# A change to a kernel

A Trainium2 kernel in Tile for eight cores. Each change is traced through the code before it is run; then its result is given, and at the end why.

## The inputs

From the reference program:

~~~python
D_MODEL = 1024
BATCH = 1
SEQ = 256
DEPTH = 2
D_RNN = D_MODEL
RG_HEADS = 4
RG_BLOCK = D_RNN // RG_HEADS
RG_CONV_WIDTH = 4
RG_C = 8.0
D_CONV = D_MODEL
CONV_KERNEL = 31
D_FF = D_MODEL * 7 // 2
N_EXPERTS = 8
TOP_K = 2
D_FF_EXPERT = D_MODEL * 7 // 2
RMS_EPS = 1e-6
LN_EPS = 1e-5
kernel_name = "hybrid_rglru_conformer_moe_trunk"
_drawn_inputs = setup_float32
def setup_float32(seed: int = 0) -> dict:
    key = jax.random.key(0)
    ks = jax.random.split(key, 32)
    f32 = jnp.float32
    n_even = (DEPTH + 1) // 2
    n_odd = DEPTH // 2
    def nrm(k, shape, fan_in):
        return jax.random.normal(k, shape, f32) * (fan_in ** -0.5)
    def small(k, shape, scale=0.02):
        return jax.random.normal(k, shape, f32) * scale
    u = jax.random.uniform(ks[11], (n_even, D_RNN), f32, minval=0.9, maxval=0.999)
    rec_lambda = jnp.log(u) - jnp.log1p(-u)
    return {
        "x": jax.random.normal(ks[0], (BATCH, SEQ, D_MODEL), f32),
        "norm_mix": 1.0 + small(ks[1], (DEPTH, D_MODEL)),
        "norm_ffn": 1.0 + small(ks[2], (DEPTH, D_MODEL)),
        "norm_out": 1.0 + small(ks[3], (D_MODEL,)),
        "rec_w_in": nrm(ks[4], (n_even, D_MODEL, 2 * D_RNN), D_MODEL),
        "rec_conv_w": nrm(ks[5], (n_even, RG_CONV_WIDTH, D_RNN), RG_CONV_WIDTH),
        "rec_conv_b": small(ks[6], (n_even, D_RNN)),
        "rec_gate_a_w": nrm(ks[7], (n_even, RG_HEADS, RG_BLOCK, RG_BLOCK), RG_BLOCK),
        "rec_gate_a_b": small(ks[8], (n_even, RG_HEADS, RG_BLOCK)),
        "rec_gate_x_w": nrm(ks[9], (n_even, RG_HEADS, RG_BLOCK, RG_BLOCK), RG_BLOCK),
        "rec_gate_x_b": small(ks[10], (n_even, RG_HEADS, RG_BLOCK)),
        "rec_lambda": rec_lambda,
        "rec_w_out": nrm(ks[12], (n_even, D_RNN, D_MODEL), D_RNN),
        "ffn_w_gate_up": nrm(ks[13], (n_even, D_MODEL, 2 * D_FF), D_MODEL),
        "ffn_w_down": nrm(ks[14], (n_even, D_FF, D_MODEL), D_FF),
        "cnv_w_pw1": nrm(ks[15], (n_odd, D_MODEL, 2 * D_CONV), D_MODEL),
        "cnv_b_pw1": small(ks[16], (n_odd, 2 * D_CONV)),
        "cnv_dw_w": nrm(ks[17], (n_odd, CONV_KERNEL, D_CONV), CONV_KERNEL),
        "cnv_dw_b": small(ks[18], (n_odd, D_CONV)),
        "cnv_ln_g": 1.0 + small(ks[19], (n_odd, D_CONV)),
        "cnv_ln_b": small(ks[20], (n_odd, D_CONV)),
        "cnv_w_pw2": nrm(ks[21], (n_odd, D_CONV, D_MODEL), D_CONV),
        "cnv_b_pw2": small(ks[22], (n_odd, D_MODEL)),
        "moe_router": nrm(ks[23], (n_odd, D_MODEL, N_EXPERTS), D_MODEL),
        "moe_w_gate_up": nrm(ks[24], (n_odd, N_EXPERTS, D_MODEL, 2 * D_FF_EXPERT), D_MODEL),
        "moe_w_down": nrm(ks[25], (n_odd, N_EXPERTS, D_FF_EXPERT, D_MODEL), D_FF_EXPERT),
    }
def setup_float32(seed=0):
    import zlib
    import numpy as np
    out = dict(_drawn_inputs(seed))
    spreads = {}
    factors = {'norm_out': 27.07,
     'rec_gate_a_b': 8.0,
     'rec_gate_x_b': 8.0,
     'cnv_ln_b': 2.967,
     'cnv_b_pw1': 3.46,
     'cnv_dw_b': 2.718,
     'cnv_ln_g': 2.818}
    for name, (base, spread) in spreads.items():
        noise = np.random.default_rng([zlib.crc32(name.encode()), seed]).standard_normal(out[name].shape)
        drawn = base * np.exp(spread * noise) if base else spread * noise
        out[name] = __import__('jax').numpy.asarray(drawn.astype(out[name].dtype))
    for name, factor in factors.items():
        out[name] = (out[name] * factor).astype(out[name].dtype)
    return out
def setup_inputs():
    return {k: jnp.asarray(v).astype(jnp.bfloat16) for k, v in setup_float32(0).items()}
~~~

## The kernel

This version passes the check below.

~~~python
import concourse.bass as bass
import concourse.tile as tile
from concourse import mybir, masks
BF = mybir.dt.bfloat16
FH = mybir.dt.float16
F32 = mybir.dt.float32
U32 = mybir.dt.uint32
I32 = mybir.dt.int32
A = mybir.AluOpType
ACT = mybir.ActivationFunctionType
ET = mybir.EngineType
PSUM = bass.MemoryType.PSUM
EIGHT = ("core_a", "core_b", "hbm")
HEAD = ("core_a", "core_b")
GROUPS = [list(range(8))]
P = 128
T = 256
CAP = 128
CAPS = (80, 96, 112, 128)
FE = 3584
RMS_EPS = 1e-6
LN_EPS = 1e-5
def input_shard_spec():
    return {
        "rec_gate_a_w": (None, HEAD, None, "hbm"),
        "rec_gate_x_w": (None, HEAD, None, "hbm"),
        "rec_gate_a_b": (None, HEAD, "hbm"),
        "rec_gate_x_b": (None, HEAD, "hbm"),
        "rec_conv_w": (None, None, HEAD),
        "rec_conv_b": (None, HEAD),
        "rec_lambda": (None, EIGHT),
        "rec_w_out": (None, None, EIGHT),
        "ffn_w_down": (None, EIGHT, None),
        "cnv_dw_w": (None, None, EIGHT),
        "cnv_dw_b": (None, EIGHT),
        "moe_w_gate_up": (None, EIGHT, None, None),
        "moe_w_down": (None, EIGHT, None, None),
    }
def kernel(tc, ins, outs):
    with tc.manual_schedule(engines={ET.PE, ET.DVE, ET.Activation, ET.Pool, ET.SP}):
        body(tc, ins, outs)
def body(tc, ins, outs):
    nc = tc.nc
    out = outs[0]
    V, G, S, PE, SP = nc.vector, nc.gpsimd, nc.scalar, nc.tensor, nc.sync
    def exchange(dst, src, repeat=None, rearrange=None):
        with tc.collective(replica_groups=GROUPS, shared_outs=[dst], sems=1) as cc:
            (recv,) = cc.sems
            inc = cc.remote_dma_broadcast_einops(dst, src, remote_sem=recv, repeat=repeat, rearrange=rearrange)
            cc.wait_inc(recv, inc, acquire=[dst])
    def exchange_stats(dst, src, sdst, ssrc):
        with tc.collective(replica_groups=GROUPS, shared_outs=[dst, sdst], sems=2) as cc:
            r0, r1 = cc.sems
            i0 = cc.remote_dma_broadcast_einops(dst, src, remote_sem=r0, repeat="R p f -> S p R f")
            i1 = cc.remote_dma_broadcast_einops(sdst, ssrc(), remote_sem=r1, repeat="R p f -> S p R f")
            cc.wait_inc(r0, i0, acquire=[dst])
            cc.wait_inc(r1, i1, acquire=[sdst])
    def load(out, in_, after=None):
        d = SP.dma_start(out=out, in_=in_)
        if after is not None:
            tc.add_manual_dep(d.ins, after.ins.name, mybir.DependencyInfo(mybir.DependencyClass.Sync, mybir.DependencyReason.DATA), reason="pace")
        return d
    with (
        tc.tile_pool(name="persist", bufs=1) as pool,
        tc.tile_pool(name="work", bufs=1) as work,
        tc.tile_pool(name="region", bufs=1) as region,
        tc.tile_pool(name="psum", bufs=1, space=PSUM) as psum,
    ):
        def ps(tag, dt=F32, n=512):
            return psum.tile([P, n], dt, name="ps_" + tag, tag=tag)
        def at(offset, shape, dt, name):
            return region.tile(shape, dt, name=name, tag=name, offset=offset)
        def slot(tag, shape, dt, name):
            return work.tile(shape, dt, name=name, tag=tag)
        xs = slot("slot0", [P, 2, 1024], BF, "xs")
        for k in range(2):
            load(xs[:, k, :], ins["x"][0, k * P:(k + 1) * P, :])
        pid = nc.partition_id()
        own = pid % 2
        rown = at(72704, [16, P], BF, "rown")
        rowa = at(72704 + 256, [13, P], BF, "rowa")
        S.dma_start(out=rown[:], in_=ins["norm_mix"].rearrange("l (k p) -> (l k) p", p=P))
        ident = work.tile([P, P], BF, name="ident")
        masks.make_identity(nc, ident[:])
        for i in range(2):
            G.dma_start(out=rowa[4 * i:4 * i + 4, :], in_=ins["rec_conv_w"][0][:, i * P:i * P + P])
        G.dma_start(out=rowa[8:10, :], in_=ins["rec_conv_b"][0].rearrange("(k p) -> k p", p=P))
        G.dma_start(out=rowa[10:11, :], in_=ins["rec_gate_a_b"][0])
        G.dma_start(out=rowa[11:12, :], in_=ins["rec_gate_x_b"][0])
        G.dma_start(out=rowa[12:13, :], in_=ins["rec_lambda"][:, :])
        rowb = at(72704 + 512, [82, P], BF, "rowb")
        w_in = ins["rec_w_in"][0].rearrange("(k p) n -> p k n", p=P)
        wx = at(0, [P, 8, T], BF, "wx")
        load(wx[:], w_in[:, :, bass.ds((pid // 2) * T + 1024, T)])
        wy = at(4096, [P, 8, P], BF, "wy")
        load(wy[:], w_in[:, :, bass.ds(pid * P, P)])
        gw = at(22528, [P, 2, 2, P], BF, "gw")
        for g, nm in enumerate(("rec_gate_a_w", "rec_gate_x_w")):
            load(gw[:, g], ins[nm][0, 0].rearrange("(k p) n -> p k n", p=P))
        xo = at(23552, [P, 2, P], BF, "xo")
        load(xo[:], ins["x"][0].rearrange("(k p) n -> p k n", p=P)[:, :, bass.ds(pid * P, P)])
        wout = at(20480, [P, 8, P], BF, "wout")
        load(wout[:], ins["rec_w_out"][0].rearrange("(k p) n -> p k n", p=P))
        fgu = at(6144, [P, 8, 7, P], BF, "fgu")
        fsrc = ins["ffn_w_gate_up"][0].rearrange("(k p) n -> p k n", p=P)
        for h in range(2):
            load(fgu[:, :, 3 * h:3 * h + 3, :].rearrange("p k i n -> p k (i n)"), fsrc[:, :, bass.ds(pid * 448 + FE * h, 384)])
        for h in range(2):
            load(fgu[:, :, 6, 64 * h:64 * h + 64], fsrc[:, :, bass.ds(pid * 448 + FE * h + 384, 64)])
        rt = work.tile([P, 8, 8], BF, name="rt")
        load(rt[:], ins["moe_router"][0].rearrange("(k p) e -> p k e", p=P))
        load(rowb[0:2, :], ins["cnv_b_pw1"][0].rearrange("(h n) -> h n", h=2)[:, bass.ds(pid * P, P)])
        fdn = at(40960, [P, 4, 1024], BF, "fdn")
        load(fdn[:, 0:3, :], ins["ffn_w_down"][0, 0:384, :].rearrange("(k p) n -> p k n", p=P))
        onesb = work.tile([P, P], BF, name="onesb")
        V.memset(onesb[:], 1.0)
        onesf = work.tile([P, P], F32, name="onesf")
        V.memset(onesf[:], 1.0)
        pw = ps("f")
        for _ in range(11):
            PE.matmul(pw[:, 0:P], lhsT=onesb[:], rhs=onesb[:], start=True, stop=True)
        mhalf = work.tile([P, 2], F32, name="mhalf")
        V.memset(mhalf[:], -0.5)
        identh = work.tile([P, P], FH, name="identh")
        V.tensor_copy(identh[:], ident[:])
        identf = work.tile([P, P], F32, name="identf")
        V.tensor_copy(identf[:], ident[:])
        ident4 = at(24064, [P, P], BF, "ident4")
        V.tensor_scalar(ident4[:], ident[:], 4.0, None, A.mult)
        upper = work.tile([P, P], BF, name="upper")
        G.affine_select(out=upper[:], in_=onesb[:], pattern=[[1, P]], compare_op=A.is_gt, fill=0.0, base=0, channel_multiplier=-1)
        iota = work.tile([P, CAP], FH, name="iota")
        G.iota(iota[:], [[1, CAP]], base=0, channel_multiplier=0, allow_small_or_imprecise_dtypes=True)
        G.dma_start(out=rowb[2:33, :], in_=ins["cnv_dw_w"][0])
        G.dma_start(out=rowb[33:34, :], in_=ins["cnv_dw_b"][:, :])
        G.dma_start(out=rowb[34:50, :], in_=ins["norm_ffn"].rearrange("l (k p) -> (l k) p", p=P))
        for i, nm in enumerate(("cnv_ln_g", "cnv_ln_b", "cnv_b_pw2")):
            G.dma_start(out=rowb[50 + 8 * i:58 + 8 * i, :], in_=ins[nm][0].rearrange("(k p) -> k p", p=P))
        limits = work.tile([1, 4], F32, name="limits")
        for i, c in enumerate(CAPS):
            V.memset(limits[:, i:i + 1], float(c))
        invh = work.tile([P, P], FH, name="invh")
        V.memset(invh[:], 1.0 / 1024)
        invb = work.tile([P, P], BF, name="invb")
        V.memset(invb[:], 1.0 / 1024)
        fill = work.tile([P, T], BF, name="fill")
        V.memset(fill[:], 0.5)
        def warm(n, src=None, tag="f"):
            pw = ps(tag)
            src = fill[:] if src is None else src
            for _ in range(n):
                PE.matmul(pw[:, 0:T], lhsT=onesb[:] if src.dtype == BF else identh[:], rhs=src, start=True, stop=True)
        def rstd(dst, src, n, eps):
            V.tensor_scalar(dst, src, 1.0 / n, eps, A.mult, A.add)
            np_, w = dst.shape
            G.tensor_tensor(dst, dst, mhalf[:np_, :w], A.pow)
        def spread(r2, name, o=None):
            dd = slot("dd", [P, 2, P], F32, "dd")
            pb = ps("m")
            for t in range(2):
                V.tensor_scalar(dd[:, t, :], identf[:], r2[:, t:t + 1], None, A.mult)
            for t in range(2):
                PE.matmul(pb[:, t * P:t * P + P], lhsT=onesf[:], rhs=dd[:, t, :], start=True, stop=True)
            if o is None:
                return pb
            rb = at(o, [P, T], F32, "rb" + name)
            S.copy(rb[:], pb[:, 0:T])
            return rb
        veca = work.tile([P, 29], F32, name="veca")
        pv = ps("y0", BF, 1024)
        ss = work.tile([P, 2], F32, name="ss")
        rs = work.tile([P, 2], F32, name="rs")
        col = work.tile([P, 12], F32, name="col")
        junk = slot("slot4", [P, 2, 1024], BF, "junk")
        for t in range(2):
            S.activation(junk[:, t, :], xs[:, t, :], ACT.Square, accum_out=ss[:, t:t + 1])
        xT = slot("slot3", [P, 8, T], FH, "xT")
        pxs = [ps("g", BF, 1024), ps("u", BF, 1024)]
        for t in range(2):
            for k in range(8):
                PE.transpose(pxs[k // 4][:, (k % 4) * T + t * P:(k % 4) * T + t * P + P], xs[:, t, k * P:k * P + P], ident[:])
            if t == 0:
                PE.transpose(pv[:, 0:16], rown[:], ident[:16, :16])
                V.tensor_copy(veca[:, 13:29], pv[:, 0:16])
                for _ in range(4):
                    PE.matmul(pw[:, 0:P], lhsT=onesb[:], rhs=onesb[:], start=True, stop=True)
        pv1 = ps("y1", BF, 1024)
        PE.transpose(pv1[:, 0:13], rowa[:], ident[:13, :13])
        def gain(k):
            src = pxs[k // 4][:, (k % 4) * T:(k % 4) * T + T]
            if k % 3 == 2:
                S.activation(xT[:, k, :], src, ACT.Copy, scale=veca[:, 13 + k:14 + k])
            else:
                V.tensor_scalar(xT[:, k, :], src, veca[:, 13 + k:14 + k], None, A.mult)
        for k in range(8):
            gain(k)
            if k == 1:
                rstd(rs[:], ss[:], 1024, RMS_EPS)
        V.tensor_copy(veca[:, 0:13], pv1[:, 0:13])
        V.scalar_tensor_tensor(col[:, 0:1], veca[:, 12:13], -1.0, veca[:, 12:13], A.mult, A.min)
        dgr = at(38912, [P, 8, P], BF, "dgr")
        for i in range(4, 8):
            G.tensor_scalar(dgr[:, i, :], ident[:], veca[:, i:i + 1], None, A.mult)
        px0, px1, py = ps("g2"), ps("u2"), ps("y1")
        warm(2)
        for k in range(8):
            PE.matmul(px0[:, 0:T], lhsT=wx[:, k, 0:P], rhs=xT[:, k, :], start=(k == 0), stop=(k == 7))
            PE.matmul(px1[:, 0:T], lhsT=wx[:, k, P:T], rhs=xT[:, k, :], start=(k == 0), stop=(k == 7))
        rb0 = spread(rs, "x")
        for k in range(8):
            PE.matmul(py[:, 0:T], lhsT=wy[:, k, :], rhs=xT[:, k, :], start=(k == 0), stop=(k == 7))
        for i in range(4):
            V.tensor_scalar(dgr[:, i, :], ident[:], veca[:, i:i + 1], None, A.mult)
        xpad = at(24576, [P, 2, T + 3], FH, "xpad")
        V.memset(xpad[:, :, 0:3], 0.0)
        rbs = at(65536, [P, T], F32, "rbs")
        S.copy(rbs[:], rb0[:, 0:T])
        S.activation(col[:, 1:2], col[:, 0:1], ACT.Exp)
        S.activation(col[:, 2:3], col[:, 1:2], ACT.Ln, bias=1.0)
        S.activation(col[:, 11:12], col[:, 0:1], ACT.Exp)
        V.tensor_tensor(xpad[:, 0, 3:], px0[:, 0:T], rbs[:], A.mult)
        V.tensor_tensor(xpad[:, 1, 3:], px1[:, 0:T], rbs[:], A.mult)
        V.tensor_scalar(col[:, 3:4], veca[:, 12:13], -1.0, 0.0, A.mult, A.max)
        V.tensor_scalar(col[:, 8:10], veca[:, 10:12], 0.5, None, A.mult)
        yv = at(27680, [P, T], F32, "yv")
        V.tensor_tensor(yv[:], py[:, 0:T], rbs[:], A.mult)
        y2 = at(28704, [P, T], F32, "y2")
        pc = [ps("g"), ps("y0")]
        for h in range(2):
            for j in range(4):
                PE.matmul(pc[h][:, 0:T], lhsT=dgr[:, 4 * h + j, :], rhs=xpad[:, h, j:j + T], start=(j == 0), stop=(j == 3))
        xc = at(25632, [P, 2, T], FH, "xc")
        V.tensor_scalar(xc[:, 0, :], pc[0][:, 0:T], veca[:, 8:9], None, A.add)
        S.activation(xc[:, 1, :], pc[1][:, 0:T], ACT.Identity, bias=veca[:, 9:10])
        S.activation(y2[:], yv[:], ACT.Square)
        pgr, pgi = ps("u"), ps("g2")
        for g, dst in ((0, pgr), (1, pgi)):
            for k in range(2):
                PE.matmul(dst[:, 0:T], lhsT=gw[:, g, k, :], rhs=xc[:, k, :], start=(k == 0), stop=(k == 1))
        V.tensor_tensor(col[:, 4:5], col[:, 2:3], col[:, 3:4], A.add)
        V.tensor_scalar(col[:, 6:7], col[:, 4:5], -8.0, None, A.mult)
        V.tensor_scalar(y2[:], y2[:], 0.044715, 1.0, A.mult, A.add)
        V.tensor_tensor(y2[:], y2[:], yv[:], A.mult)
        ty = at(29728, [P, T], F32, "ty")
        tr = at(30752, [P, 2, T], F32, "tr")
        S.activation(tr[:, 0, :], pgr[:, 0:T], ACT.Tanh, scale=0.5, bias=col[:, 8:9])
        a2 = at(33824, [P, T], F32, "a2")
        S.activation(a2[:], tr[:, 0, :], ACT.Exp, scale=col[:, 6:7], bias=col[:, 6:7])
        S.activation(tr[:, 1, :], pgi[:, 0:T], ACT.Tanh, scale=0.5, bias=col[:, 9:10])
        S.activation(ty[:], y2[:], ACT.Tanh, scale=0.7978845608028654)
        xcf = at(26656, [P, T], F32, "xcf")
        V.tensor_copy(xcf[:], xc[:, bass.ds(own, 1), :].rearrange("p o t -> p (o t)"))
        u = at(35872, [P, T], F32, "u")
        V.scalar_tensor_tensor(u[:], tr[:, 1, :], 1.0, xcf[:], A.add, A.mult)
        ge2 = at(37920, [P, T], F32, "ge2")
        V.scalar_tensor_tensor(ge2[:], ty[:], 1.0, yv[:], A.add, A.mult)
        mu = at(34848, [P, T], F32, "mu")
        S.activation(mu[:], a2[:], ACT.Sqrt, scale=-1.0, bias=1.0)
        av = at(32800, [P, T], F32, "av")
        S.activation(av[:], a2[:], ACT.Sqrt)
        V.tensor_tensor(u[:], u[:], mu[:], A.mult)
        hs = at(36896, [P, T], F32, "hs")
        V.tensor_tensor_scan(hs[:], av[:], u[:], 0.0, A.mult, A.add)
        yh = at(64512, [P, T], FH, "yh")
        V.tensor_tensor(yh[:], hs[:], ge2[:], A.mult)
        S.activation(col[:, 7:8], col[:, 0:1], ACT.Silu)
        yg = slot("slot2", [P, 8, T], FH, "yg")
        exchange(yg[:], yh[:], repeat="R p f -> S p R f")
        vecb = work.tile([P, 74], F32, name="vecb")
        pv2 = ps("m", BF, 1024)
        warm(20)
        PE.transpose(pv2[:, 0:74], rowb[0:74, :], ident[:74, :74])
        V.tensor_copy(vecb[:], pv2[:, 0:74])
        hg = work.tile([P, 1], F32, name="hg")
        V.tensor_scalar(hg[:], vecb[:, 1:2], 0.5, None, A.mult)
        dgc = at(49152, [P, 31, P], BF, "dgc")
        def taps(a, b):
            for j in range(a, b):
                m = V.tensor_scalar(dgc[:, j, :], ident[:], vecb[:, 2 + j:3 + j], 0.5, A.mult, A.mult)
            return m
        m_p1 = taps(0, 3)
        taps(3, 11)
        wh = work.tile([P, 7], F32, name="wh")
        V.tensor_scalar(wh[:], vecb[:, 26:33], 0.5, None, A.mult)
        warm(12, yh[:])
        ph = ps("m")
        for t in range(2):
            PE.matmul(ph[:, t * P:t * P + P], lhsT=xo[:, t, :], rhs=ident4[:], start=(t == 0), stop=False)
        for k in range(8):
            PE.matmul(ph[:, 0:T], lhsT=wout[:, k, :], rhs=yg[:, k, :], start=False, stop=(k == 7))
        h1b = at(65536 + 6720, [P, T], FH, "h1b")
        S.activation(h1b[:], ph[:, 0:T], ACT.Copy, scale=0.25)
        h1g = slot("slot0", [P, 8, T], FH, "h1g")
        sg1 = work.tile([P, 8, 2], F32, name="sg1")
        sg2 = work.tile([P, 8, 2], F32, name="sg2")
        pace = []
        def token_squares(src, name):
            def make():
                sq = at(66560 if name == "1" else 67584, [P, T], BF, "sq" + name)
                S.activation(sq[:], src, ACT.Square)
                pst = ps("y0")
                for t in range(2):
                    PE.matmul(pst[:, t:t + 1], lhsT=sq[:, t * P:t * P + P], rhs=onesb[:, 0:1], start=True, stop=True)
                st = work.tile([P, 2], F32, name="st" + name)
                pace.append(V.tensor_copy(st[:], pst[:, 0:2]))
                return st[:]
            return make
        exchange_stats(h1g[:], h1b[:], sg1[:], token_squares(h1b[:], "1"))
        pw1 = at(57344, [P, 2, 8, P], BF, "pw1")
        psrc = ins["cnv_w_pw1"][0].rearrange("(k p) n -> p k n", p=P)
        load(pw1[:, 0], psrc[:, :, bass.ds(pid * P, P)], after=m_p1)
        load(pw1[:, 1], psrc[:, :, bass.ds(pid * P + 1024, P)])
        taps(11, 24)
        warm(14, h1b[:])
        def token_rstd(sg, name):
            r2 = work.tile([P, 2], F32, name="r2" + name)
            V.tensor_reduce(r2[:], sg[:].rearrange("p r t -> p t r"), mybir.AxisListType.X, A.add)
            rstd(r2[:], r2[:], 1024, RMS_EPS)
            return r2
        hn = slot("slot3", [P, 8, T], FH, "hn")
        for k in range(8):
            V.tensor_scalar(hn[:, k, :], h1g[:, k, :], vecb[:, 34 + k:35 + k], None, A.mult)
        r1 = token_rstd(sg1, "a")
        gsrc = ins["moe_w_gate_up"][0, 0].rearrange("(k p) (h n) -> p k h n", p=P, h=2)
        dsrc = ins["moe_w_down"][0, 0].rearrange("(k p) n -> p k n", p=P)
        gu = [None] * 7
        wd = [None] * 7
        bulk = []
        for b in range(7):
            bulk += [("g", b, 0, 0), ("g", b, 1, 0), ("g", b, 0, 1), ("g", b, 1, 1)]
            if b:
                bulk += [("d", b - 1, 0, 0), ("d", b - 1, 0, 1)]
        bulk += [("d", 6, 0, 0), ("d", 6, 0, 1)]
        def load_bulk(n, after=None):
            for _ in range(n):
                kind, b, h, q = bulk.pop(0)
                if kind == "g":
                    if gu[b] is None:
                        gu[b] = pool.tile([P, 8, 2, 512], BF, name="gu%d" % b) if b < 6 else at(0, [P, 8, 2, 512], BF, "gu6")
                    load(gu[b][:, 4 * q:4 * q + 4, h, :], gsrc[:, 4 * q:4 * q + 4, h, b * 512:b * 512 + 512], after)
                else:
                    if wd[b] is None:
                        wd[b] = at((24576, 32768, 40960, 49152, 57344, 65536, 16384)[b], [P, 4, 1024], BF, "wd%d" % b)
                    load(wd[b][:, 2 * q:2 * q + 2, :], dsrc[:, 4 * b + 2 * q:4 * b + 2 * q + 2, :], after)
                after = None
        load(fdn[0:64, 3, :], ins["ffn_w_down"][0, 384:448, :], after=pace[0])
        g4 = at(22528, [4, 2, T], BF, "g4")
        load(g4[:, 0, :], ins["norm_ffn"][1].rearrange("(j f) -> j f", j=4))
        load(g4[:, 1, :], ins["norm_out"].rearrange("(j f) -> j f", j=4))
        load_bulk(8)
        pf = [ps("g"), ps("g2"), ps("u"), ps("u2")]
        for i in range(4):
            for k in range(8):
                if i < 3:
                    for h in range(2):
                        PE.matmul(pf[i][:, h * T:h * T + T], lhsT=fgu[:, k, 3 * h + i, :], rhs=hn[:, k, :],
                                  start=(k == 0 and h == 0), stop=(k == 7 and h == 1))
                else:
                    PE.matmul(pf[3][:, 0:T], lhsT=fgu[:, k, 6, :], rhs=hn[:, k, :], start=(k == 0), stop=(k == 7))
            if i == 0:
                rb1 = spread(r1, "a", 65536)
        actf = at(61440, [P, 4, T], FH, "actf")
        gs = slot("slot5", [P, 4, T], F32, "gs")
        us = slot("slot2", [P, 4, T], F32, "us")
        for i in range(4):
            m = P if i < 3 else 64
            V.tensor_tensor(gs[0:m, i, :], pf[i][0:m, 0:T], rb1[0:m, :], A.mult)
            S.activation(gs[0:m, i, :], gs[0:m, i, :], ACT.Silu)
            usl = pf[i][:, T:2 * T] if i < 3 else pf[3][64:P, 0:T]
            V.tensor_tensor(us[0:m, i, :], usl, rb1[P - m:P, :], A.mult)
            V.tensor_tensor(actf[0:m, i, :], us[0:m, i, :], gs[0:m, i, :], A.mult)
        part = slot("slot4", [P, 8, T], FH, "part")
        pd = [ps("y0"), ps("y1"), ps("g"), ps("g2"), ps("u")]
        def fdown(bk, i):
            m = P if i < 3 else 64
            w = 2 if bk < 3 else 1
            for c in range(w):
                ch = 2 * bk + c if bk < 4 else 7
                PE.matmul(pd[bk][:, c * T:c * T + T], lhsT=fdn[0:m, i, ch * P:ch * P + P], rhs=actf[0:m, i, :],
                          start=(i == 0 and c == 0), stop=(i == 3 and c == w - 1))
        for i in range(3):
            fdown(0, i)
            fdown(1, i)
        fdown(0, 3)
        fdown(1, 3)
        for i in range(4):
            fdown(2, i)
        for i in range(4):
            fdown(3, i)
            fdown(4, i)
        for bk in range(3):
            o = part[:, 2 * bk:2 * bk + 2, :].rearrange("p a b -> p (a b)")
            if bk == 1:
                V.tensor_copy(o, pd[bk][:])
            else:
                S.copy(o, pd[bk][:])
        m_p3 = V.tensor_copy(part[:, 6, :], pd[3][:, 0:T])
        S.copy(part[:, 7, :], pd[4][:, 0:T])
        prt = slot("slot1", [P, 8, T], FH, "prt")
        exchange(prt[:], part[:], rearrange="R p S f -> S p R f")
        s4 = at(70208, [4, 4, 32], BF, "s4")
        V.tensor_copy(s4[:], ident[0:4, 0:4].unsqueeze(2).to_broadcast([4, 4, 32]))
        pgg = ps("y0")
        PE.matmul(pgg[:], lhsT=s4[:].rearrange("p a b -> p (a b)"), rhs=g4[:].rearrange("p a b -> p (a b)"), start=True, stop=True)
        gfo = work.tile([P, 2, T], BF, name="gfo")
        S.copy(gfo[:].rearrange("p a b -> p (a b)"), pgg[:])
        blk = work.tile([P, P], F32, name="blk")
        for j in range(4):
            V.tensor_scalar(blk[:, 32 * j:32 * j + 32], identf[:, 0:32], 1.0 / 1024, None, A.mult)
            for i in range(1, 4):
                V.scalar_tensor_tensor(blk[:, 32 * j:32 * j + 32], identf[:, 32 * i:32 * i + 32], 1.0 / 1024,
                                       blk[:, 32 * j:32 * j + 32], A.mult, A.add)
        warm(16, part[:, 6, :])
        ph2 = ps("m")
        PE.matmul(ph2[:, 0:T], lhsT=identh[:], rhs=h1b[:], start=True, stop=False)
        for k in range(8):
            PE.matmul(ph2[:, 0:T], lhsT=identh[:], rhs=prt[:, k, :], start=False, stop=(k == 7))
        h2b = at(65536 + 7232, [P, T], FH, "h2b")
        V.tensor_copy(h2b[:], ph2[:, 0:T])
        h2g = slot("slot2", [P, 8, T], FH, "h2g")
        exchange_stats(h2g[:], h2b[:], sg2[:], token_squares(ph2[:, 0:T], "2"))
        load_bulk(1, after=m_p3)
        warm(13, h2b[:])
        hn2 = slot("slot3", [P, 8, T], FH, "hn2")
        r2 = token_rstd(sg2, "b")
        for k in range(8):
            V.tensor_scalar(hn2[:, k, :], h2g[:, k, :], veca[:, 21 + k:22 + k], None, A.mult)
        pw2 = at(0, [P, 8, 1024], BF, "pw2")
        w2src = ins["cnv_w_pw2"][0].rearrange("(k p) n -> p k n", p=P)
        for h in range(2):
            load(pw2[:, 4 * h:4 * h + 4, :], w2src[:, 4 * h:4 * h + 4, :], after=pace[1])
        load_bulk(2)
        pvg, pvv = ps("g"), ps("u")
        for k in range(8):
            PE.matmul(pvg[:, 0:T], lhsT=pw1[:, 1, k, :], rhs=hn2[:, k, :], start=(k == 0), stop=(k == 7))
        def pvv_part(ks):
            for k in ks:
                PE.matmul(pvv[:, 0:T], lhsT=pw1[:, 0, k, :], rhs=hn2[:, k, :], start=(k == 0), stop=(k == 7))
        pvv_part(range(0, 3))
        rb2 = spread(r2, "b", 66560 + 2048)
        pvv_part(range(3, 8))
        warm(8)
        tg = at(66560, [P, T], F32, "tg")
        V.tensor_tensor(tg[:], pvg[:, 0:T], rb2[:], A.mult)
        S.activation(tg[:], tg[:], ACT.Tanh, scale=0.5, bias=hg[:])
        tv = slot("slot1", [P, T], F32, "tv")
        V.tensor_tensor(tv[:], pvv[:, 0:T], rb2[:], A.mult)
        V.tensor_scalar(tv[:], tv[:], vecb[:, 0:1], None, A.add)
        up = at(65536 + 4096, [P, 30 + T], FH, "up")
        V.memset(up[:, 0:30], 0.0)
        V.scalar_tensor_tensor(up[:, 30:], tg[:], 1.0, tv[:], A.add, A.mult)
        pcv = ps("m")
        for j in range(24):
            PE.matmul(pcv[:, 0:T], lhsT=dgc[:, j, :], rhs=up[:, j:j + T], start=(j == 0), stop=False)
        cacc = at(67584, [P, T], FH, "cacc")
        V.tensor_scalar(cacc[:], up[:, 24:24 + T], wh[:, 0:1], None, A.mult)
        for j in range(25, 31):
            V.scalar_tensor_tensor(cacc[:], up[:, j:j + T], wh[:, j - 24:j - 23], cacc[:], A.mult, A.add)
        PE.matmul(pcv[:, 0:T], lhsT=identh[:], rhs=cacc[:], start=False, stop=True)
        uc = at(65024, [P, T], FH, "uc")
        S.activation(uc[:], pcv[:, 0:T], ACT.Identity, bias=vecb[:, 33:34])
        ut = work.tile([P, 8, 32], FH, name="ut")
        exchange(ut[:], uc[:].rearrange("p (s t) -> p s t", s=8), rearrange="R p S f -> S p R f")
        h2o = work.tile([P, 8, 32], FH, name="h2o")
        m_p5 = V.tensor_copy(h2o[:], h2g[:, :, bass.ds(pid * 32, 32)])
        V.tensor_tensor(h2o[:], h2o[:], vecb[:, 66:74].unsqueeze(2).to_broadcast([P, 8, 32]), A.add)
        S.activation(col[:, 8:9], col[:, 11:12], ACT.Sqrt)
        warm(9, uc[:])
        load_bulk(5, after=m_p5)
        pl, pq = ps("g"), ps("u")
        for k in range(8):
            PE.matmul(pl[:, 0:32], lhsT=invh[:], rhs=ut[:, k, :], start=(k == 0), stop=(k == 7))
        un = at(65536 + 5696, [P, 8, 32], F32, "un")
        V.tensor_tensor(un[:], ut[:], pl[:, 0:32].unsqueeze(1).to_broadcast([P, 8, 32]), A.subtract)
        usq = at(65536 + 4672, [P, 8, 32], BF, "usq")
        S.activation(usq[:], un[:], ACT.Square)
        ug = slot("slot1", [P, 8, 32], F32, "ug")
        V.tensor_tensor(ug[:], un[:], vecb[:, 50:58].unsqueeze(2).to_broadcast([P, 8, 32]), A.mult)
        warm(8)
        for k in range(8):
            PE.matmul(pq[:, 0:32], lhsT=invb[:], rhs=usq[:, k, :], start=(k == 0), stop=(k == 7))
        vr = work.tile([P, 2, 32], F32, name="vr")
        V.tensor_scalar(vr[:, 0, :], pq[:, 0:32], 1.0, LN_EPS, A.mult, A.add)
        S.activation(vr[:, 0, :], vr[:, 0, :], ACT.Sqrt)
        S.activation(col[:, 9:10], col[:, 0:1], ACT.Silu)
        V.reciprocal(vr[:, 1, :], vr[:, 0, :])
        V.tensor_tensor(ug[:], ug[:], vr[:, 1, :].unsqueeze(1).to_broadcast([P, 8, 32]), A.mult)
        V.tensor_tensor(ug[:], ug[:], vecb[:, 58:66].unsqueeze(2).to_broadcast([P, 8, 32]), A.add)
        sl = work.tile([P, 8, 32], FH, name="sl")
        S.activation(sl[:], ug[:], ACT.Silu)
        warm(14)
        p3 = ps("g2")
        for k in range(8):
            for j in range(4):
                PE.matmul(p3[32 * j:32 * j + 32, 0:T], lhsT=sl[:, k, :], rhs=pw2[:, k, j * T:j * T + T], start=(k == 0), stop=False)
        for k in range(8):
            j, o = k // 2, (k % 2) * P
            PE.matmul(p3[32 * j:32 * j + 32, o:o + P], lhsT=h2o[:, k, :], rhs=identh[:], start=False, stop=(k % 2 == 1))
        s3 = work.tile([P, 2], F32, name="s3")
        jk = slot("dd", [P, T], F32, "jk")
        def row_rstd(src, o, early=None, mid=None):
            S.activation(jk[:], src, ACT.Square, accum_out=s3[:, o:o + 1])
            if early:
                early()
            pr = ps("m")
            PE.matmul(pr[:, 0:1], lhsT=blk[:], rhs=s3[:, o:o + 1], start=True, stop=True)
            r = work.tile([P, 1], F32, name="rr%d" % o)
            if mid:
                mid()
            rstd(r[:], pr[:, 0:1], 1.0, RMS_EPS)
            return r
        hm = work.tile([P, T], FH, name="hm")
        V.tensor_tensor(hm[:], p3[:, 0:T], gfo[:, 0, :], A.mult)
        ha = slot("slot0", [P, 2, 1024], FH, "ha")
        gates = work.tile([32, 9], F32, name="gates")
        ga = work.tile([P, 2, 9], F32, name="ga")
        with tc.collective(replica_groups=GROUPS, shared_outs=[ha[:], ga[:]], sems=2) as cc:
            rh, rg = cc.sems
            inc = 0
            for j in range(4):
                for x in range(2):
                    inc += cc.remote_dma_broadcast_einops(
                        ha[:, x, j * T:j * T + T], hm[32 * j + 16 * x:32 * j + 16 * x + 16, :],
                        remote_sem=rh, repeat="R t f -> S (R t) f")
            ptr = ps("u", FH, 1024)
            hmT = work.tile([P, 2, P], FH, name="hmT")
            def early():
                for o in range(2):
                    PE.transpose(ptr[:, o * P:o * P + P], hm[:, o * P:o * P + P], identh[:])
            def mid():
                pace.append(V.tensor_copy(hmT[:], ptr[:, 0:2 * P].rearrange("p (a b) -> p a b", a=2)))
            r3 = row_rstd(p3[:, 0:T], 0, early, mid)
            plg = ps("g")
            for k in range(8):
                j, o = k // 2, k % 2
                PE.matmul(plg[0:32, 0:8], lhsT=hmT[:, o, 32 * j:32 * j + 32], rhs=rt[:, k, :], start=(k == 0), stop=(k == 7))
            lgt = work.tile([32, 8], F32, name="lgt")
            V.tensor_copy(lgt[:], plg[0:32, 0:8])
            m8 = work.tile([32, 8], F32, name="m8")
            pace.append(V.max(m8[:], lgt[:]))
            df = work.tile([32, 2], F32, name="df")
            V.tensor_tensor(df[:, 0:1], m8[:, 0:1], m8[:, 1:2], A.subtract)
            i8 = work.tile([32, 8], U32, name="i8")
            V.max_index(i8[:], m8[:], lgt[:])
            V.tensor_tensor(df[:, 0:1], df[:, 0:1], r3[0:32, :], A.mult)
            S.activation(df[:, 1:2], df[:, 0:1], ACT.Tanh, scale=0.5)
            V.tensor_copy(gates[:, 8:9], r3[0:32, :])
            i8f = work.tile([32, 2], F32, name="i8f")
            V.tensor_copy(i8f[:], i8[:, 0:2])
            gt = work.tile([32, 3, 8], F32, name="gt")
            for i in range(2):
                V.tensor_scalar(gt[:, i, :], iota[0:32, 0:8], i8f[:, i:i + 1], 0.5, A.is_equal, A.mult)
            V.tensor_tensor(gt[:, 2, :], gt[:, 0, :], gt[:, 1, :], A.subtract)
            V.tensor_tensor(gt[:, 0, :], gt[:, 0, :], gt[:, 1, :], A.add)
            m_p7 = V.scalar_tensor_tensor(gates[:, 0:8], gt[:, 2, :], df[:, 1:2], gt[:, 0, :], A.mult, A.add)
            ginc = 0
            for x in range(2):
                ginc += cc.remote_dma_broadcast_einops(ga[:, x, :], gates[16 * x:16 * x + 16, :], remote_sem=rg, repeat="R t e -> S (R t) e")
            load_bulk(1, after=pace[3])
            cc.wait_inc(rh, inc, acquire=[ha[:]])
            cc.wait_inc(rg, ginc, acquire=[ga[:]])
        h3 = work.tile([P, T], F32, name="h3")
        V.tensor_copy(h3[:], p3[:, 0:T])
        warm(15, hmT[:].rearrange("p a b -> p (a b)"))
        load_bulk(len(bulk), after=m_p7)
        mk = work.tile([P, 2], BF, name="mk")
        V.tensor_scalar(mk[:], ga[:, :, bass.ds(pid, 1)].rearrange("p x o -> p (x o)"), 0.0, None, A.is_gt)
        mr = work.tile([P, 2], F32, name="mr")
        V.tensor_tensor(mr[:], mk[:], ga[:, :, 8], A.mult)
        pp = ps("m")
        PE.matmul(pp[:, 0:2], lhsT=upper[:], rhs=mk[:], start=True, stop=False)
        PE.matmul(pp[:, 1:2], lhsT=onesb[:], rhs=mk[:, 0:1], start=False, stop=False)
        for x in range(2):
            PE.matmul(pp[:, 2:3], lhsT=onesb[:], rhs=mk[:, x:x + 1], start=False, stop=(x == 1))
        pos = work.tile([P, 3], F32, name="pos")
        V.tensor_copy(pos[:], pp[:, 0:3])
        hT = slot("slot3", [P, 8, CAP], FH, "hT")
        sel = work.tile([P, 2, CAP], FH, name="sel")
        selg = work.tile([P, 2, CAP], FH, name="selg")
        def select(dst, scale):
            for x in range(2):
                V.tensor_scalar(dst[:, x, :], iota[:], pos[:, x:x + 1], scale[:, x:x + 1], A.is_equal, A.mult)
        def gather():
            for h in range(2):
                pgt = ps(("g", "u")[h])
                for kk in range(4):
                    for x in range(2):
                        PE.matmul(pgt[:, kk * CAP:kk * CAP + CAP], lhsT=ha[:, x, (4 * h + kk) * P:(4 * h + kk + 1) * P], rhs=sel[:, x, :], start=(x == 0), stop=(x == 1))
                S.copy(hT[:, 4 * h:4 * h + 2, :], pgt[:, 0:2 * CAP].rearrange("p (a b) -> p a b", a=2))
                V.tensor_copy(hT[:, 4 * h + 2:4 * h + 4, :], pgt[:, 2 * CAP:4 * CAP].rearrange("p (a b) -> p a b", a=2))
        select(sel, mr)
        over = work.tile([1, 4], F32, name="over")
        V.tensor_scalar(over[:], limits[:], pos[0:1, 2:3], None, A.is_lt)
        arm = work.tile([1, 1], I32, name="arm")
        with nc.allow_low_precision("small integer"):
            V.tensor_reduce(arm[:], over[:], mybir.AxisListType.X, A.add)
        gather()
        gm = work.tile([P, 2], F32, name="gm")
        V.tensor_copy(gm[:], ga[:, :, bass.ds(pid, 1)].rearrange("p x o -> p (x o)"))
        select(selg, gm)
        sgT = work.tile([P, 2, 2, P], FH, name="sgT")
        sgs = slot("slot5", [P, 2, 512], F32, "sgs")
        ye = slot("slot2", [P, 2, 1024], FH, "ye")
        yo = slot("slot4", [P, 2, 1024], FH, "yo")
        am = [work.tile([P, 512], FH, name="am%d" % i) for i in range(2)]
        def act(b, n, o):
            pgb = ps("g2" if b % 2 == 0 else "g")
            pub = ps("u2" if b % 2 == 0 else "u")
            for h, dst in ((0, pgb), (1, pub)):
                for i in range(4):
                    for k in range(8):
                        PE.matmul(dst[:, i * n:i * n + n], lhsT=gu[b][:, k, h, i * P:i * P + P], rhs=hT[:, k, 0:n], start=(k == 0), stop=(k == 7))
            yield
            S.activation(sgs[:, b % 2, 0:4 * n], pgb[:, 0:4 * n], ACT.Silu)
            V.tensor_tensor(am[b % 2][:, 0:4 * n], sgs[:, b % 2, 0:4 * n], pub[:, 0:4 * n], A.mult)
            yield
        def down(yp, b, n, order):
            w = CAP if b < 2 else n
            for i, h in order:
                PE.matmul(yp[h][:], lhsT=am[b % 2][:, i * w:i * w + CAP], rhs=wd[b][:, i, h * 512:h * 512 + 512],
                          start=(b == 0 and i == 0), stop=(b == 6 and i == 3))
        both = [(i, h) for i in range(4) for h in range(2)]
        def head(yp, o):
            a = act(0, CAP, o)
            next(a)
            psg = ps("m", FH, 1024)
            for x in range(2):
                PE.transpose(psg[:, x * P:x * P + P], selg[:, x, :], identh[:])
            next(a)
            a = act(1, CAP, o)
            next(a)
            down(yp, 0, CAP, both)
            V.tensor_copy(sgT[:, o, :, :], psg[:, 0:2 * P].rearrange("p (a b) -> p a b", a=2))
            next(a)
        def rest(yp, n, last, o):
            for b in range(2, 7):
                a = act(b, n, o)
                next(a)
                down(yp, b - 1, n, both)
                next(a)
            down(yp, 6, n, [(i, h) for h in range(2) for i in range(4)])
            for h in range(2):
                S.copy(ye[0:n, o, h * 512:h * 512 + 256], yp[h][0:n, 0:256])
                V.tensor_copy(ye[0:n, o, h * 512 + 256:h * 512 + 512], yp[h][0:n, 256:512])
                if last:
                    scatter(n, o, h)
        def scatter(n, o, h):
            for x in range(2):
                po = ps(("g", "g2", "u", "u2")[2 * x + h])
                for i in range(o + 1):
                    m = P if i < o else n
                    PE.matmul(po[:], lhsT=sgT[0:m, i, x, :], rhs=ye[0:m, i, h * 512:h * 512 + 512], start=(i == 0), stop=(i == o))
                if x:
                    V.tensor_copy(yo[:, x, h * 512:h * 512 + 512], po[:])
                else:
                    S.copy(yo[:, x, h * 512:h * 512 + 512], po[:])
        dispatch = {e: nc.values_load(arm[0:1, 0:1], engines=[e], min_val=0, max_val=4) for e in (ET.PE, ET.DVE, ET.Activation)}
        hint = tc.switch_hint(dispatch, 5, "expert")
        yp = [ps("y0"), ps("y1")]
        head(yp, 0)
        for case in tc.Switch(dispatch, 5, hint):
            if case < 4:
                rest(yp, CAPS[case], True, 0)
            else:
                rest(yp, CAP, False, 0)
                V.tensor_scalar(pos[:], pos[:], -float(CAP), None, A.add)
                select(sel, mr)
                gather()
                select(selg, gm)
                head(yp, 1)
                rest(yp, CAP, True, 1)
        yr = slot("slot1", [P, 8, T], FH, "yr")
        with tc.collective(replica_groups=GROUPS, shared_outs=[yr[:]], sems=1) as cc:
            (recv,) = cc.sems
            inc = 0
            for j in range(4):
                for x in range(2):
                    inc += cc.remote_dma_broadcast_einops(
                        yr[32 * j + 16 * x:32 * j + 16 * x + 16, :, :], yo[:, x, j * T:j * T + T],
                        remote_sem=recv, rearrange="R (S t) f -> S t R f")
            cc.wait_inc(recv, inc, acquire=[yr[:]])
        pf3 = ps("y0")
        PE.matmul(pf3[:, 0:T], lhsT=identf[:], rhs=h3[:], start=True, stop=False)
        for k in range(8):
            PE.matmul(pf3[:, 0:T], lhsT=identh[:], rhs=yr[:, k, :], start=False, stop=(k == 7))
        r4 = row_rstd(pf3[:, 0:T], 1)
        of = work.tile([P, T], BF, name="of")
        V.scalar_tensor_tensor(of[:], pf3[:, 0:T], r4[:], gfo[:, 1, :], A.mult, A.mult)
        oa = slot("slot2", [P, 8, T], BF, "oa")
        exchange(oa[:], of[:], repeat="R p f -> S p R f")
        for j in range(4):
            (nc.sync, nc.scalar)[j % 2].dma_start(
                out=out[0].rearrange("(r t) n -> t r n", r=8)[:, :, j * T:j * T + T], in_=oa[32 * j:32 * j + 32, :, :])
~~~

## The check

Each version is built for the chip and then run in the instruction-level simulator with its race detector on. The run must end, and the outputs must be finite and agree with the reference within bounds. A version can fail by a data race, a semaphore race, a deadlock, NaN or inf, wrong values, a read of memory that it has not written, or a refusal by the build. The simulator fills memory that was never written with NaN and refuses most reads of bytes that still belong to an earlier tile. Tile gives a tile its slot at its first write; tiles of one tag take their slots in the order in which the code first writes them, while other ready work may be reordered; a deadlock over slots is found when the kernel is built.

## Change 1, to the kernel above

~~~diff
--- before.py
+++ after.py
@@ -83,7 +83,7 @@
         ident = work.tile([P, P], BF, name="ident")
         masks.make_identity(nc, ident[:])
         for i in range(2):
-            G.dma_start(out=rowa[4 * i:4 * i + 4, :], in_=ins["rec_conv_w"][0][:, i * P:i * P + P])
+            S.dma_start(out=rowa[4 * i:4 * i + 4, :], in_=ins["rec_conv_w"][0][:, i * P:i * P + P])
         G.dma_start(out=rowa[8:10, :], in_=ins["rec_conv_b"][0].rearrange("(k p) -> k p", p=P))
         G.dma_start(out=rowa[10:11, :], in_=ins["rec_gate_a_b"][0])
         G.dma_start(out=rowa[11:12, :], in_=ins["rec_gate_x_b"][0])
@@ -131,11 +131,6 @@
         G.affine_select(out=upper[:], in_=onesb[:], pattern=[[1, P]], compare_op=A.is_gt, fill=0.0, base=0, channel_multiplier=-1)
         iota = work.tile([P, CAP], FH, name="iota")
         G.iota(iota[:], [[1, CAP]], base=0, channel_multiplier=0, allow_small_or_imprecise_dtypes=True)
-        G.dma_start(out=rowb[2:33, :], in_=ins["cnv_dw_w"][0])
-        G.dma_start(out=rowb[33:34, :], in_=ins["cnv_dw_b"][:, :])
-        G.dma_start(out=rowb[34:50, :], in_=ins["norm_ffn"].rearrange("l (k p) -> (l k) p", p=P))
-        for i, nm in enumerate(("cnv_ln_g", "cnv_ln_b", "cnv_b_pw2")):
-            G.dma_start(out=rowb[50 + 8 * i:58 + 8 * i, :], in_=ins[nm][0].rearrange("(k p) -> k p", p=P))
         limits = work.tile([1, 4], F32, name="limits")
         for i, c in enumerate(CAPS):
             V.memset(limits[:, i:i + 1], float(c))
@@ -154,11 +149,15 @@
             V.tensor_scalar(dst, src, 1.0 / n, eps, A.mult, A.add)
             np_, w = dst.shape
             G.tensor_tensor(dst, dst, mhalf[:np_, :w], A.pow)
-        def spread(r2, name, o=None):
+        def spread_diag(r2):
             dd = slot("dd", [P, 2, P], F32, "dd")
-            pb = ps("m")
             for t in range(2):
                 V.tensor_scalar(dd[:, t, :], identf[:], r2[:, t:t + 1], None, A.mult)
+            return dd
+        def spread(r2, name, o=None, dd=None):
+            if dd is None:
+                dd = spread_diag(r2)
+            pb = ps("m")
             for t in range(2):
                 PE.matmul(pb[:, t * P:t * P + P], lhsT=onesf[:], rhs=dd[:, t, :], start=True, stop=True)
             if o is None:
@@ -185,10 +184,9 @@
                 for _ in range(4):
                     PE.matmul(pw[:, 0:P], lhsT=onesb[:], rhs=onesb[:], start=True, stop=True)
         pv1 = ps("y1", BF, 1024)
-        PE.transpose(pv1[:, 0:13], rowa[:], ident[:13, :13])
         def gain(k):
             src = pxs[k // 4][:, (k % 4) * T:(k % 4) * T + T]
-            if k % 3 == 2:
+            if k >= 4:
                 S.activation(xT[:, k, :], src, ACT.Copy, scale=veca[:, 13 + k:14 + k])
             else:
                 V.tensor_scalar(xT[:, k, :], src, veca[:, 13 + k:14 + k], None, A.mult)
@@ -201,9 +199,15 @@
         dgr = at(38912, [P, 8, P], BF, "dgr")
         for i in range(4, 8):
             G.tensor_scalar(dgr[:, i, :], ident[:], veca[:, i:i + 1], None, A.mult)
-        px0, px1, py = ps("g2"), ps("u2"), ps("y1")
-        warm(2)
-        for k in range(8):
+        G.dma_start(out=rowb[2:33, :], in_=ins["cnv_dw_w"][0])
+        G.dma_start(out=rowb[33:34, :], in_=ins["cnv_dw_b"][:, :])
+        G.dma_start(out=rowb[34:50, :], in_=ins["norm_ffn"].rearrange("l (k p) -> (l k) p", p=P))
+        for i, nm in enumerate(("cnv_ln_g", "cnv_ln_b", "cnv_b_pw2")):
+            G.dma_start(out=rowb[50 + 8 * i:58 + 8 * i, :], in_=ins[nm][0].rearrange("(k p) -> k p", p=P))
+        px0, px1, py = ps("g2"), ps("u2"), ps("f")
+        for k in (0, 4, 1, 5, 2, 6, 3, 7):
+            if k == 1:
+                PE.transpose(pv1[:, 0:13], rowa[:], ident[:13, :13])
             PE.matmul(px0[:, 0:T], lhsT=wx[:, k, 0:P], rhs=xT[:, k, :], start=(k == 0), stop=(k == 7))
             PE.matmul(px1[:, 0:T], lhsT=wx[:, k, P:T], rhs=xT[:, k, :], start=(k == 0), stop=(k == 7))
         rb0 = spread(rs, "x")
@@ -214,7 +218,7 @@
         xpad = at(24576, [P, 2, T + 3], FH, "xpad")
         V.memset(xpad[:, :, 0:3], 0.0)
         rbs = at(65536, [P, T], F32, "rbs")
-        S.copy(rbs[:], rb0[:, 0:T])
+        V.tensor_copy(rbs[:], rb0[:, 0:T])
         S.activation(col[:, 1:2], col[:, 0:1], ACT.Exp)
         S.activation(col[:, 2:3], col[:, 1:2], ACT.Ln, bias=1.0)
         S.activation(col[:, 11:12], col[:, 0:1], ACT.Exp)
@@ -268,7 +272,7 @@
         exchange(yg[:], yh[:], repeat="R p f -> S p R f")
         vecb = work.tile([P, 74], F32, name="vecb")
         pv2 = ps("m", BF, 1024)
-        warm(20)
+        warm(36)
         PE.transpose(pv2[:, 0:74], rowb[0:74, :], ident[:74, :74])
         V.tensor_copy(vecb[:], pv2[:, 0:74])
         hg = work.tile([P, 1], F32, name="hg")
@@ -410,7 +414,7 @@
             for i in range(1, 4):
                 V.scalar_tensor_tensor(blk[:, 32 * j:32 * j + 32], identf[:, 32 * i:32 * i + 32], 1.0 / 1024,
                                        blk[:, 32 * j:32 * j + 32], A.mult, A.add)
-        warm(16, part[:, 6, :])
+        warm(14, part[:, 6, :])
         ph2 = ps("m")
         PE.matmul(ph2[:, 0:T], lhsT=identh[:], rhs=h1b[:], start=True, stop=False)
         for k in range(8):
@@ -422,8 +426,11 @@
         load_bulk(1, after=m_p3)
         warm(13, h2b[:])
         hn2 = slot("slot3", [P, 8, T], FH, "hn2")
-        r2 = token_rstd(sg2, "b")
-        for k in range(8):
+        for k in range(8):
+            if k == 1:
+                r2 = token_rstd(sg2, "b")
+            if k == 6:
+                dd2 = spread_diag(r2)
             V.tensor_scalar(hn2[:, k, :], h2g[:, k, :], veca[:, 21 + k:22 + k], None, A.mult)
         pw2 = at(0, [P, 8, 1024], BF, "pw2")
         w2src = ins["cnv_w_pw2"][0].rearrange("(k p) n -> p k n", p=P)
@@ -436,8 +443,8 @@
         def pvv_part(ks):
             for k in ks:
                 PE.matmul(pvv[:, 0:T], lhsT=pw1[:, 0, k, :], rhs=hn2[:, k, :], start=(k == 0), stop=(k == 7))
+        rb2 = spread(r2, "b", 66560 + 2048, dd2)
         pvv_part(range(0, 3))
-        rb2 = spread(r2, "b", 66560 + 2048)
         pvv_part(range(3, 8))
         warm(8)
         tg = at(66560, [P, T], F32, "tg")
@@ -462,8 +469,8 @@
         ut = work.tile([P, 8, 32], FH, name="ut")
         exchange(ut[:], uc[:].rearrange("p (s t) -> p s t", s=8), rearrange="R p S f -> S p R f")
         h2o = work.tile([P, 8, 32], FH, name="h2o")
-        m_p5 = V.tensor_copy(h2o[:], h2g[:, :, bass.ds(pid * 32, 32)])
-        V.tensor_tensor(h2o[:], h2o[:], vecb[:, 66:74].unsqueeze(2).to_broadcast([P, 8, 32]), A.add)
+        V.tensor_copy(h2o[:], h2g[:, :, bass.ds(pid * 32, 32)])
+        m_p5 = V.tensor_tensor(h2o[:], h2o[:], vecb[:, 66:74].unsqueeze(2).to_broadcast([P, 8, 32]), A.add)
         S.activation(col[:, 8:9], col[:, 11:12], ACT.Sqrt)
         warm(9, uc[:])
         load_bulk(5, after=m_p5)
@@ -516,12 +523,11 @@
         ga = work.tile([P, 2, 9], F32, name="ga")
         with tc.collective(replica_groups=GROUPS, shared_outs=[ha[:], ga[:]], sems=2) as cc:
             rh, rg = cc.sems
-            inc = 0
-            for j in range(4):
-                for x in range(2):
-                    inc += cc.remote_dma_broadcast_einops(
-                        ha[:, x, j * T:j * T + T], hm[32 * j + 16 * x:32 * j + 16 * x + 16, :],
-                        remote_sem=rh, repeat="R t f -> S (R t) f")
+            def send(js):
+                return sum(cc.remote_dma_broadcast_einops(
+                    ha[:, x, j * T:j * T + T], hm[32 * j + 16 * x:32 * j + 16 * x + 16, :],
+                    remote_sem=rh, repeat="R t f -> S (R t) f") for j in js for x in range(2))
+            inc = send((0, 1))
             ptr = ps("u", FH, 1024)
             hmT = work.tile([P, 2, P], FH, name="hmT")
             def early():
@@ -530,6 +536,7 @@
             def mid():
                 pace.append(V.tensor_copy(hmT[:], ptr[:, 0:2 * P].rearrange("p (a b) -> p a b", a=2)))
             r3 = row_rstd(p3[:, 0:T], 0, early, mid)
+            inc += send((2, 3))
             plg = ps("g")
             for k in range(8):
                 j, o = k // 2, k % 2
@@ -561,7 +568,7 @@
             cc.wait_inc(rg, ginc, acquire=[ga[:]])
         h3 = work.tile([P, T], F32, name="h3")
         V.tensor_copy(h3[:], p3[:, 0:T])
-        warm(15, hmT[:].rearrange("p a b -> p (a b)"))
+        warm(27, hmT[:].rearrange("p a b -> p (a b)"))
         load_bulk(len(bulk), after=m_p7)
         mk = work.tile([P, 2], BF, name="mk")
         V.tensor_scalar(mk[:], ga[:, :, bass.ds(pid, 1)].rearrange("p x o -> p (x o)"), 0.0, None, A.is_gt)
@@ -639,10 +646,10 @@
                 down(yp, b - 1, n, both)
                 next(a)
             down(yp, 6, n, [(i, h) for h in range(2) for i in range(4)])
-            for h in range(2):
-                S.copy(ye[0:n, o, h * 512:h * 512 + 256], yp[h][0:n, 0:256])
-                V.tensor_copy(ye[0:n, o, h * 512 + 256:h * 512 + 512], yp[h][0:n, 256:512])
-                if last:
+            S.copy(ye[0:n, o, 0:512], yp[0][0:n, :])
+            V.tensor_copy(ye[0:n, o, 512:1024], yp[1][0:n, :])
+            if last:
+                for h in range(2):
                     scatter(n, o, h)
         def scatter(n, o, h):
             for x in range(2):
@@ -687,7 +694,11 @@
         of = work.tile([P, T], BF, name="of")
         V.scalar_tensor_tensor(of[:], pf3[:, 0:T], r4[:], gfo[:, 1, :], A.mult, A.mult)
         oa = slot("slot2", [P, 8, T], BF, "oa")
-        exchange(oa[:], of[:], repeat="R p f -> S p R f")
+        with tc.collective(replica_groups=GROUPS, shared_outs=[oa[:]], sems=2) as cc:
+            incs = [cc.remote_dma_broadcast_einops(oa[64 * i:64 * i + 64], of[64 * i:64 * i + 64, :], remote_sem=cc.sems[i], repeat="R p f -> S p R f")
+                    for i in range(2)]
+            for i in range(2):
+                cc.wait_inc(cc.sems[i], incs[i], acquire=[oa[64 * i:64 * i + 64]])
         for j in range(4):
             (nc.sync, nc.scalar)[j % 2].dma_start(
                 out=out[0].rearrange("(r t) n -> t r n", r=8)[:, :, j * T:j * T + T], in_=oa[32 * j:32 * j + 32, :, :])
~~~

### Trace

1. The hunks, in order.
 - Rows 0-7 of `rowa` move from the `G` queue to the `S` queue.
 - The six `rowb[2:74]` loads leave their place after `iota`.
 - `spread` is split into `spread_diag` (tag "dd") and a matmul part (PSUM tag "m").
 - `PE.transpose(pv1[:, 0:13], rowa[:], ...)` is removed from just after `pv1 = ps("y1", BF, 1024)`; `gain` sends k >= 4 to `S`.
 - The `rowb` loads reappear after the four `G.tensor_scalar(dgr...)`; `py` moves from tag "y1" to "f"; `warm(2)` goes; the k loop becomes (0,4,1,5,2,6,3,7) with the `pv1` transpose at `k == 1`.
 - `rbs` is copied by `V` in place of `S`.
 - Warm counts change: 20 to 36, 16 to 14, 15 to 27.
 - `token_rstd(sg2, "b")` and `spread_diag(r2)` go inside the `hn2` loop; `spread` moves ahead of the first `pvv_part`.
 - `m_p5` names the second `h2o` instruction.
 - The `hm` broadcasts split into `send((0, 1))` and `send((2, 3))`.
 - `ye` copies become one per bank, with both scatters after them.
 - The last exchange uses two semaphores, 64 partitions each.

2. `S.dma_start(out=rowa[4 * i:4 * i + 4, :], ...)`: i=0 writes rows 0-3, i=1 rows 4-7; `G` still writes 8-9, 10, 11, 12. All 13 rows have a writer. The Trainium skill's DMA page lists scalar as a legal HWDGE issuer for a plain load, and this has no cast (BF to BF). This closes.

3. `rowb`: rows 0:2 come from the SP load, 2:33, 33, 34:50, 50:58, 58:66, 66:74 from `G`. The only reader is `PE.transpose(pv2[:, 0:74], rowb[0:74, :], ...)`, still later in the code than the moved loads. The names `rowb` and `ins` are in scope. This closes.

4. The moved transpose. Are all readers of `pv1` still after its write? The lines between the two hunks that touch `pv1` must be located. Old lines 185-194 end at the `V.tensor_scalar` branch of `gain`. The next hunk begins at old line 201, `dgr = at(38912, ...)`. Old lines 195-200 are therefore:
 - `for k in range(8):`, `gain(k)`, `if k == 1:`, `rstd(...)`
 - `V.tensor_copy(veca[:, 0:13], pv1[:, 0:13])`
 - `V.scalar_tensor_tensor(col[:, 0:1], veca[:, 12:13], ...)`
 The new numbering agrees: 195-200 map to 193-198, and the hunk starts at +199. No line of these six is changed.

5. The new order of the `pv1` accesses is thus: `pv1 = ps("y1", BF, 1024)`, which writes nothing; then `V.tensor_copy(veca[:, 0:13], pv1[:, 0:13])`; then the `dgr` scaling on `G`; the six loads; and only at the third trip of the k loop `PE.transpose(pv1[:, 0:13], rowa[:], ...)`. Trips: k=0 gives px0/px1 with start; k=4 accumulates; k=1 transposes `pv1` and then accumulates. The read stands ahead of the only write.

6. Could another write have filled those bytes under that name? `pv1` is written nowhere else. Tag "y1" before this point has no other tile: `pv` is "y0", `pxs` are "g" and "u", `pw` is "f". So even the physical bank has had no write in this kernel. Could the copy be held until the transpose by dependency tracking? Tile records an instruction's dependencies against accesses already traced. At the copy there is no producer of `pv1`; the later transpose becomes a write after a read, so it waits for the copy, the opposite of what is needed. A manual schedule over PE, DVE, Activation, Pool and SP gives no printed line that reorders the copy past it.

7. What the copy gives if executed: never-written PSUM, which the simulator holds as NaN. Consumers include `col[:, 0:1]` from `veca[:, 12:13]`, `dgr[:, i, :]` from `veca[:, i:i + 1]`, the biases `veca[:, 8:9]`, `veca[:, 9:10]`, and `veca[:, 10:12]`. Every output would be tainted through `xc`. But the first fault is the read itself. There is also the slot question: Tile gives `pv1` its slot at its first write, so at the copy the tile has no slot yet. The exact message of the builder or simulator is not printed; the class is a read of a tile never written.

8. `veca[:, 13:29]` for `gain` comes from `pv`, transposed in the `t == 0` branch and copied there, before `gain`. It is unaffected. For k=4..7, `S.activation` reads `pxs[1]` (tag "u"); for k=0..3 `V` reads `pxs[0]` (tag "g"). Each bank now has one reader, which is legal.

9. `py = ps("f")`: the earlier "f" tile is `pw`, whose last matmuls are the four in the `t == 0` branch. `warm(2)`, which would have opened another "f" tile, is gone. The next "f" tile is in `warm(36)`, after the `yv` read of `py`. In the k loop, start occurs at k=0, the first trip, and stop at k=7, the last. px0 and px1 sit in separate banks, so no start clears the other's bits. This closes.

10. `rbs`: `rb0` is in "m", read by `V` instead of `S`; `pv2` takes "m" later. An fp32 PSUM read by VectorE is legal on the Trainium skill's PSUM page. This closes.

11. `hn2` loop: k=0 scales; at k=1 `r2` is made from `sg2`; at k=6 `dd2` is made from `r2`, already defined. `dd`'s previous tile was read by the `spread(r1, ...)` matmuls earlier. `jk`, the next "dd" tile, comes after the `rb2` matmuls. `pb` in "m" follows the `ph2` reads `h2b` and `sq2`. Moving `spread` ahead of `pvv_part(range(0, 3))` touches a different bank ("u"). This closes.

12. `send`: js (0,1) makes four broadcasts, (2,3) four more; x is 0 or 1, source rows 32j+16x as before. `inc` is the total of eight before `cc.wait_inc(rh, inc, ...)`. `hm` is not written in between. This closes.

13. `ye`: `S` reads only yp[0] and writes columns 0:512; `V` reads only yp[1] and writes 512:1024; `scatter(n, o, h)` reads both written halves, rows 0:n. With `last` false only the copies run. This closes.

14. Final exchange: half i writes `oa[64i:64i+64]` with its own semaphore and waits its own increment; j=0,1 read rows 0-63, j=2,3 rows 64-127, all covered by the two acquires. How the builder treats acquiring a slice of `shared_outs` is not printed; nothing in the lines contradicts it.

15. Forecast: the deciding fault is step 5, certain on every schedule: `V.tensor_copy(veca[:, 0:13], pv1[:, 0:13])` comes before the only write of `pv1`. It is first met as a read of a never-written tile. NaN spreading is the follow-on, and a refusal by the builder because the tile has no slot is the nearest alternative.

Verdict before the run: it reads memory that it has not written, or goes out of bounds (chance of passing: 3 in 100).

### Result

The version read memory that it had not written, or went out of bounds.

~~~text
concourse.bass_interp.WorkerFailure: Worker process crashed during simulation: 1 (exit code 1), 2 (exit code 1), 3 (exit code 1), 4 (exit code 1), 5 (exit code 1), 6 (exit code 1), 7 (exit code 1), 8 (exit code 1)
Worker 1 raised RuntimeError: Attempt to read data for psum tensor ps_y1_226 (id: 5) accessed memory that's uninitialized
(The other workers' errors are in this exception's `raised`, and on stderr.)
~~~

## Why change 1 failed

Another version passed the same check. Against the failing version:

~~~diff
--- before.py
+++ after.py
@@ -194,6 +194,12 @@
             gain(k)
             if k == 1:
                 rstd(rs[:], ss[:], 1024, RMS_EPS)
+        px0, px1, py = ps("g2"), ps("u2"), ps("f")
+        for k in (0, 4, 1, 5, 2, 6, 3, 7):
+            if k == 1:
+                PE.transpose(pv1[:, 0:13], rowa[:], ident[:13, :13])
+            PE.matmul(px0[:, 0:T], lhsT=wx[:, k, 0:P], rhs=xT[:, k, :], start=(k == 0), stop=(k == 7))
+            PE.matmul(px1[:, 0:T], lhsT=wx[:, k, P:T], rhs=xT[:, k, :], start=(k == 0), stop=(k == 7))
         V.tensor_copy(veca[:, 0:13], pv1[:, 0:13])
         V.scalar_tensor_tensor(col[:, 0:1], veca[:, 12:13], -1.0, veca[:, 12:13], A.mult, A.min)
         dgr = at(38912, [P, 8, P], BF, "dgr")
@@ -204,12 +210,6 @@
         G.dma_start(out=rowb[34:50, :], in_=ins["norm_ffn"].rearrange("l (k p) -> (l k) p", p=P))
         for i, nm in enumerate(("cnv_ln_g", "cnv_ln_b", "cnv_b_pw2")):
             G.dma_start(out=rowb[50 + 8 * i:58 + 8 * i, :], in_=ins[nm][0].rearrange("(k p) -> k p", p=P))
-        px0, px1, py = ps("g2"), ps("u2"), ps("f")
-        for k in (0, 4, 1, 5, 2, 6, 3, 7):
-            if k == 1:
-                PE.transpose(pv1[:, 0:13], rowa[:], ident[:13, :13])
-            PE.matmul(px0[:, 0:T], lhsT=wx[:, k, 0:P], rhs=xT[:, k, :], start=(k == 0), stop=(k == 7))
-            PE.matmul(px1[:, 0:T], lhsT=wx[:, k, P:T], rhs=xT[:, k, :], start=(k == 0), stop=(k == 7))
         rb0 = spread(rs, "x")
         for k in range(8):
             PE.matmul(py[:, 0:T], lhsT=wy[:, k, :], rhs=xT[:, k, :], start=(k == 0), stop=(k == 7))
~~~

The change deletes `PE.transpose(pv1[:, 0:13], rowa[:], ident[:13, :13])` from its place right after `pv1 = ps("y1", BF, 1024)` and puts it inside the reordered k loop, under `if k == 1:`. The reader `V.tensor_copy(veca[:, 0:13], pv1[:, 0:13])` stays above that loop. When the copy is traced, `pv1` has no writer, and no earlier tile carries tag "y1", so the copy has no producer to wait for. The later transpose can only be ordered behind the read. The copy therefore reads a PSUM tile never written, and the message names that tag: "psum tensor ps_y1_226 ... accessed memory that's uninitialized". The deciding rule is code order, with the message confirming it.

In the repair, the hunk that adds `px0, px1, py = ...` and the loop above the copy supplies the writer first, and the hunk that removes the old loop avoids doing it twice. This cures the fault.

A chip would be harmed: the Trainium skill's PSUM page says nothing resets PSUM data within a process, so the copy would take zeros or an earlier kernel's bytes as the conv weights, biases and lambda in `veca[:, 0:13]` (not run).

The trace in hindsight. The forecast was right. Step 5 decided it, by placing the copy ahead of the only write of `pv1`, and step 6 excluded any other writer of tag "y1". Steps 4 to 6 rested on old lines left out of the diff but printed in the kernel, and their reconstruction holds. Step 7 left open the form of the message; the result settles it as an uninitialized PSUM read in the simulator, not a refusal by the builder over a missing slot. Step 14 left open acquiring a slice of `shared_outs`; the passing version differs only in the printed reordering, so it keeps that final exchange and passes with it. The other checks in steps 8 to 13 likewise concern lines the passing version keeps.

To carry over. When a producer is moved into a later loop, look for every reader of its tile between the old place and the new one, including unchanged lines that fall between the diff's hunks.
